# A change to a kernel

A Trainium2 kernel in raw Bass. Each change is traced through the code before it is run; then its result is given, and at the end why.

## The inputs

From the reference program:

~~~python
D_MODEL = 2048
BATCH = 1
SEQ = 256
DEPTH = 2
D_FOURIER = D_MODEL // 2
FOURIER_GROUPS = 8
FOURIER_GROUP_DIM = D_FOURIER // FOURIER_GROUPS
V_HEAD_DIM = 128
D_ATTN = D_MODEL // 2
N_HEADS = D_ATTN // V_HEAD_DIM
QK_NOPE_DIM = 128
QK_ROPE_DIM = 64
QK_HEAD_DIM = QK_NOPE_DIM + QK_ROPE_DIM
Q_LORA_RANK = D_MODEL // 4
KV_LORA_RANK = D_MODEL // 8
D_MIX = D_FOURIER + D_ATTN
IN_SPLITS = (D_FOURIER, D_FOURIER, Q_LORA_RANK, KV_LORA_RANK, QK_ROPE_DIM, D_ATTN)
D_IN = sum(IN_SPLITS)
ROPE_THETA = 10000.0
Q_BLOCK = 128
NORM_EPS = 1e-6
DEEPNORM_ALPHA = (2 * DEPTH) ** 0.25
DEEPNORM_BETA = (8 * DEPTH) ** -0.25
DEPTH_2 = 1
N_META = 16
POOL_WIDTH = D_MODEL // 2
POOL_WINDOWS = (2, 4, 8, 16)
N_POOL_GROUPS = len(POOL_WINDOWS)
POOL_GROUP_DIM = POOL_WIDTH // N_POOL_GROUPS
CONV_WIDTH = D_MODEL // 2
CONV_KERNEL = 31
D_FF = 4 * D_MODEL
IN_COLS = POOL_WIDTH + 2 * CONV_WIDTH + 2 * D_MODEL
RMS_EPS = 1e-6
LN_EPS = 1e-5
_drawn_inputs = setup_inputs
def setup_inputs(seed=0):
    out = dict(first_inputs(seed))
    for name, value in second_inputs(seed + 1).items():
        if name != "x":
            out[name + "_2"] = value
    return out
def setup_inputs(seed=0):
    import zlib
    import numpy as np
    out = dict(_drawn_inputs(seed))
    spreads = {}
    factors = {'b_ada': 6.314,
     'q_norm': 8.0,
     'w_q_b': 3.469,
     'kv_norm': 8.0,
     'b_dw_2': 3.34,
     'conv_ln_b_2': 6.497}
    for name, (base, spread) in spreads.items():
        noise = np.random.default_rng([zlib.crc32(name.encode()), seed]).standard_normal(out[name].shape)
        drawn = base * np.exp(spread * noise) if base else spread * noise
        out[name] = __import__('jax').numpy.asarray(drawn.astype(out[name].dtype))
    for name, factor in factors.items():
        out[name] = (out[name] * factor).astype(out[name].dtype)
    return out
~~~

## The kernel

This version passes the check below. Parts that the changes do not touch are left out, as marked.

~~~python
from contextlib import ExitStack, contextmanager
import numpy as np
import concourse.bass as bass
from concourse import mybir
F32 = mybir.dt.float32
F32R = mybir.dt.float32r
I32 = mybir.dt.int32
ALU = mybir.AluOpType
ACT = mybir.ActivationFunctionType
AX = mybir.AxisListType
P = 128
T = 256
META = 16
TM = T + META
D = 2048
KT = D // P
DEPTH = 2
HEADS = 8
GROUPS = 8
ROPE = 64
QT = 512 // P
CT = 256 // P
LAT = QT + CT + 1
# ... lines 24 to 26 left out
FF_BLOCKS = 8192 // D
ALPHA = (2 * DEPTH) ** 0.25
SM_SCALE = 1.0 / float(np.sqrt(192.0))
# ... lines 30 to 38 stand in the diff
B2_MIX = DEPTH * PER_LAYER
MIX = 5
B2_GRP = B2_MIX + MIX * CONV
# ... lines 42 to 44 left out
CHUNKS = B2_FF + 2 * KT * FF_BLOCKS
ADA = 3 * DEPTH * KT
ADA0 = 2 * KT
# ... lines 48 to 53 left out
for _name, _n in VECTORS:
    COL[_name] = NV
# ... lines 56 to 62 stand in the diff
    def link(self, ins, lag=0):
# ... lines 64 to 66 left out
        self.eng.wait_ge(self.sem, n if self.i is None else self.i * self.per + n)
    @contextmanager
    def loop(self, start, end, per):
        base = self.n
# ... lines 71 to 75 left out
def build(nc, stream, ada0, ada, vectors, rows, taps, consts, positions, x, meta, out):
    with ExitStack() as ctx:
        def sb(name, cols, dt=F32):
            return ctx.enter_context(nc.sbuf_tensor(name, [P, cols], dt))
        def sem(name):
            return ctx.enter_context(nc.semaphore(name))
        raw = sb("raw", RAW * CH)
        w_hi = sb("w_hi", 2 * CH, F32R)
        w_lo = sb("w_lo", 2 * CH, F32R)
        area = sb("area", 3 * CH)
# ... lines 86 to 94 left out
        rope = sb("rope", T)
        sc = sb("sc", 4 * T)
        ln = sb("ln", 64)
        rs = sb("rs", 2 * T)
        zs = sb("zs", T)
        th = sb("th", TM)
# ... lines 101 to 103 left out
        ones = sb("ones", P)
        csil = sb("csil", 2 * KT)
# ... lines 106 to 108 left out
        row = rs
        taps_w = rope[:, 0:TAPS * CONV]
        mu = grow[:, 0:T]
        ps = ctx.enter_context(nc.psum_tensor("ps", [P, 8 * 512], F32))
        def bank(b, a=0, n=T):
            return ps[:, b * 512 + a:b * 512 + a + n]
# ... lines 115 to 124 left out
        def out_bank(j, t):
            return ((6, 7), (0, 1))[j % 2][t]
# ... lines 127 to 141 left out
            return ln[:, 56 + 4 * t + j:56 + 4 * t + j + n]
# ... lines 143 to 151 stand in the diff
            return vec[:, bass.ds(COL[name] + i, n)]
# ... lines 153 to 156 left out
        dft_hi, dft_lo = st[:, 0:4 * T], st[:, 4 * T:8 * T]
        u_hi, u_lo = st[:, 8 * T:9 * T], st[:, 9 * T:10 * T]
# ... lines 159 to 163 left out
        cw_hi, cw_lo = y_hi[:, 8 * T:16 * T], y_lo[:, 8 * T:16 * T]
# ... lines 165 to 168 left out
        def a_tile(t, k, lo=META, n=T):
            return t[:, bass.ds(k * TM + lo, n)]
# ... lines 171 to 177 stand in the diff
        ada_landed = [sem("ada_landed0"), sem("ada_landed1")]
# ... lines 179 to 181 left out
        mod_ready = sem("mod_ready")
# ... lines 183 to 185 left out
        ones_set, c_tanh, c_ready = sem("ones_set"), sem("c_tanh"), sem("c_ready")
# ... lines 187 to 189 left out
        ln_var, ln_std = sem("ln_var"), sem("ln_std")
        tok_var, tok_std = sem("tok_var"), sem("tok_std")
        staged, tr_ps, fm_y, fm_hi, ln_lo = (sem(n) for n in ("staged", "tr_ps", "fm_y", "fm_hi", "ln_lo"))
        taps_in = sem("taps_in")
        grow_in, aff_in, aff_done = sem("grow_in"), sem("aff_in"), sem("aff_done")
        first_tok, z_done = sem("first_tok"), sem("z_done")
# ... lines 196 to 202 stand in the diff
        z_tanh, z_ready = sem("z_tanh"), sem("z_ready")
# ... lines 204 to 225 left out
        NORM = {n: i for i, n in enumerate(("meta", "lat0", "lat1", "conv"))}
# ... lines 227 to 229 left out
        block = ctx.enter_context(nc.Block())
# ... lines 231 to 265 stand in the diff
            sp.wait_ge(landed[0], 8 * (CHUNKS - 1))
            load(CHUNKS - 1, 0, False)
            for q in range(4):
                sp.wait_ge(y_out, 2 * q + 2)
# ... lines 270 to 273 left out
        def _(pool):
# ... lines 275 to 306 left out
            row(grow[:, :], R_MIX, grow_in)
            pool.wait_ge(wo_out, 8)
# ... lines 309 to 318 stand in the diff
            def a_ops(k):
                return a_tile(a_hi, k), a_tile(a_lo, k)
# ... lines 321 to 324 left out
            def half(g, h):
                pe.wait_ge(lo_ready, 2 * g + h + 1)
            def blocks(par, o, ops, ks, first, last, w0=0):
                for k in ks:
                    r = mm3(o, wb(par, w0 + k), ops(k), first and k == ks[0], last and k == ks[-1])
                return r
            def chunk(g, par, o, ops):
                half(g, 0)
                blocks(par, o, ops, range(8), True, False)
                half(g, 1)
                blocks(par, o, ops, range(8, 16), False, True).then_inc(weights_used, 1)
            def turn_tokens(n, q):
# ... lines 337 to 346 left out
                for i in range(4):
                    for t in range(2):
                        if n < 3:
                            src = staged_buf(q)[:, t * BLK + i * P:t * BLK + (i + 1) * P]
                        else:
# ... lines 352 to 357 stand in the diff
                        half(g + c, q // 2)
                    for k in range(4 * q, 4 * q + 4):
                        if k % 2 == 0:
                            pe.wait_ge(ln_lo, 8 * n + k // 2 + 1)
                        o = mm3(outs[c], wb((g + c) % 2, k), ops(k), k == 0, k == KT - 1)
                    if q == 3:
                        o.then_inc(weights_used, 1)
            def first_two(g, outs, ops, n):
                turn_tokens(n, 0)
                turn_tokens(n, 1)
                two_chunks(g, outs, ops, n, 0)
                turn_tokens(n, 2)
                two_chunks(g, outs, ops, n, 1)
                turn_tokens(n, 3)
                two_chunks(g, outs, ops, n, 2)
                two_chunks(g, outs, ops, n, 3)
# ... lines 374 to 407 left out
            def gate_sum(l):
# ... lines 409 to 411 left out
                for b in range(4):
# ... lines 413 to 487 stand in the diff
                        tile_, trig = j // 2, j % 2
                        at, rhs = tile_ * T + trig * P, (2 * trig + tile_) * T
# ... lines 490 to 527 stand in the diff
                        pe.wait_ge(z_ready, 16 * l + GROUPS)
# ... lines 529 to 550 left out
                def attend(h, first=False):
                    pe.wait_ge(pt_l, 8 * l + h + 1)
                    pe.wait_ge(v_l, 8 * l + h + 1)
                    if not first:
                        pe.wait_ge(y_mul, 16 * l + GROUPS + h)
                    for k in range(2):
                        o = mm3(bank(4), (vv_hi[:, k * P:(k + 1) * P], vv_lo[:, k * P:(k + 1) * P]),
                                (pt_hi[:, k * T:(k + 1) * T], pt_lo[:, k * T:(k + 1) * T]), k == 0, k == 1)
# ... lines 559 to 565 stand in the diff
                    half(g + 1, 0)
                    if first:
                        pe.wait_ge(y_mul, 16 * l + GROUPS)
                    else:
                        pe.wait_ge(z_ready, 16 * l + GROUPS + h)
# ... lines 571 to 596 left out
                for c in range(16):
# ... lines 598 to 600 left out
                    if c == 3:
# ... lines 602 to 608 stand in the diff
                        attend(HEADS - 1)
# ... lines 610 to 712 left out
                    up(f, i, b, False)
# ... lines 714 to 729 stand in the diff
                ac.activation(of, of, ACT.Sqrt).then_inc(ln_std, 1)
            def root(name, t, eps, n=1, scale=1.0):
# ... lines 732 to 737 left out
            def modulated(n, q):
                ac.wait_ge(tr_ps, 4 * n + q + 1)
                for i in range(4):
                    m = 4 * q + i
                    ac.activation(staged_buf(q)[:, i * T:(i + 1) * T], turned_tile(n, m), ACT.Identity,
                                  scale=mod[:, (2 * n + 1) * KT + m:(2 * n + 1) * KT + m + 1],
                                  bias=mod[:, 2 * n * KT + m:2 * n * KT + m + 1]).then_inc(fm_y, 1)
            def scaled(n, q, gain):
                ac.wait_ge(tr_ps, 4 * n + q + 1)
                for m in range(4 * q, 4 * q + 4):
                    ac.activation(a_tile(a_hi, m), turned_tile(n, m), ACT.Copy, scale=v(gain, m)).then_inc(fm_hi, 1)
            ac.wait_ge(vec_in, 16)
            ac.activation(csil[:, 0:KT], v("c", 0, KT), ACT.Tanh, scale=0.5).then_inc(c_tanh, 1)
            def take_row(r):
# ... lines 752 to 812 stand in the diff
                group(0, True)
                with ac.Fori(1, GROUPS // 2 + 1) as q:
# ... lines 815 to 871 left out
                if l == 0:
                    root("post0", 0, 1e-6)
                    after(g + 15, g + 15)
# ... lines 875 to 883 stand in the diff
# ... lines 884 to 1045 left out
            root("outb", 1, floor_(1), scale=1.0 / D)
# ... lines 1047 to 1065 stand in the diff
                return t.unsqueeze(1).to_broadcast([P, k, T])
            def tiles(t, k):
                return t.rearrange("p (k t) -> p k t", k=k)
            def add_ada(a, par):
                ve.wait_ge(ada_landed[par], 8 * (a - par) + (16 - 8 * ADA0))
                if not (isinstance(a, int) and a == ADA0):
                    ve.wait_ge(ada_step, a - ADA0)
                ve.scalar_tensor_tensor(out=ada_acc, in0=ada_ring[:, par * CH:(par + 1) * CH],
                                        scalar=csil[:, bass.ds(KT + a % KT, 1)], in1=ada_acc,
                                        op0=ALU.mult, op1=ALU.add).then_inc(ada_step, 1)
# ... lines 1076 to 1109 left out
            def stage(n, q):
                for t in range(2):
                    to = staged_buf(q)[:, t * BLK:(t + 1) * BLK]
                    if n < 2:
                        o = ve.tensor_scalar(to, xt(t, q), mean(t), rstd_(t), ALU.subtract, ALU.mult)
                    else:
                        o = ve.tensor_scalar(to, xt(t, q), rstd_(t), None, ALU.mult)
                    o.then_inc(staged, 1)
            def split_modulated(n, i):
# ... lines 1119 to 1122 left out
                sub_hi(two_tiles(a_lo, i), tiles(pair, 2), two_tiles(a_hi, i)).then_inc(ln_lo, 1)
            def split_scaled(n, i, gain):
                ve.wait_ge(fm_hi, 16 + KT * (n - 2) + 2 * i + 2)
                for m in (2 * i, 2 * i + 1):
                    o = ve.scalar_tensor_tensor(out=a_tile(a_lo, m), in0=turned_tile(n, m), scalar=v(gain, m),
# ... lines 1128 to 1134 stand in the diff
            ve.tensor_scalar(csil[:, KT:2 * KT], csil[:, KT:2 * KT], 0.5, None, ALU.mult).then_inc(c_ready, 1)
# ... lines 1136 to 1187 left out
            own.link(ve.tensor_scalar(rope[:, :], rope[:, :], sign, None, ALU.mult))
# ... lines 1189 to 1247 stand in the diff
                    if tiles_[0] == 0:
                        ve.wait_ge(ln_std, NORM[f"lat{l}"] + 1)
# ... lines 1250 to 1272 left out
                def gate(t, b):
                    ve.wait_ge(z_tanh, 16 * l + t + 1)
                    ve.scalar_tensor_tensor(out=zs[:, :], in0=th[:, 0:T], scalar=1.0, in1=bank(b),
                                            op0=ALU.add, op1=ALU.mult).then_inc(z_ready, 1)
                def after_ada(g, base, a, par, with_ada):
                    if with_ada:
# ... lines 1279 to 1307 stand in the diff
                sub_hi(kr_lo, bank(4), kr_hi).then_inc(kr_l, 1)
                ve.wait_ge(yf_ps, 8 * (l + 1))
                ve.wait_ge(z_ready, 16 * l + GROUPS)
# ... lines 1311 to 1315 left out
                def head(h, first, with_ada):
                    a = 2 * h + (A + KT + 2)
                    g, g0 = G + L_HEAD + 2 * h, G + L_HEAD
                    ve.wait_ge(q_h, 3 * (8 * l + h) + 1)
                    ve.tensor_tensor(sc[:, 3 * T:4 * T], bank(0, T), rope[:, :], ALU.mult).then_inc(qr_rot, 1)
                    sub_hi(qn_lo, bank(0), qn_hi).then_inc(q_l, 1)
                    ve.wait_ge(q_h, 3 * (8 * l + h) + 2)
                    sub_hi(kn_lo, bank(1), kn_hi).then_inc(q_l, 1)
                    ve.wait_ge(q_h, 3 * (8 * l + h) + 3)
# ... lines 1325 to 1334 stand in the diff
                        y_tile(GROUPS + h - 1, bank(4))
                        ve.wait_ge(y_mul, 16 * l + GROUPS + h)
# ... lines 1337 to 1403 left out
                if l == 0:
# ... lines 1405 to 1419 left out
                    for q in range(4):
                        split_modulated(1, 2 * q)
                        split_modulated(1, 2 * q + 1)
# ... lines 1423 to 1428 stand in the diff
                    centred(1)
# ... lines 1430 to 1665 left out
def by_tile(w):
    k, n = w.shape
    return w.reshape(k // P, P, n // P, P).transpose(2, 1, 0, 3).reshape(n // P, P, k)
def by_block(w):
    k, n = w.shape
    return w.reshape(k // (4 * P), 4, P, n // BLK, BLK).transpose(3, 0, 2, 1, 4).reshape(-1, P, 4 * BLK)
def padded(chunks):
    out = np.zeros((chunks.shape[0], P, CH), np.float32)
    out[:, :, :chunks.shape[2]] = chunks
    return out
def columns(a):
    return np.asarray(a).reshape(-1, P).T
def swap_halves(w):
    h = ROPE // 2
    return np.concatenate([w[..., h:], w[..., :h]], axis=-1)
# ... lines 1681 to 1683 left out
def weight_stream(i):
    parts = []
    cos_s, sin_s = dft(T)
    cos_c, sin_c = dft(P)
    seq = np.concatenate([t.reshape(2, P, T).transpose(1, 0, 2).reshape(P, 2 * T) for t in (cos_s, -sin_s)], axis=1)
    seq = seq.astype(np.float32)
    chan = np.concatenate([cos_c, sin_c], axis=1).astype(np.float32)
# ... lines 1691 to 1701 stand in the diff
        rp = np.concatenate([rp, swap_halves(rp)], axis=-1)
        head = np.concatenate([nope, rp, wkv[:, :, :, 0], wkv[:, :, :, 1]], axis=0)
        head = head.transpose(2, 1, 0, 3).reshape(HEADS, P, 12 * P)
        parts.append(np.stack([padded(head), by_tile(za)], axis=1).reshape(2 * HEADS, P, CH))
# ... lines 1706 to 1719 left out
    parts.append(np.concatenate([up, down.reshape(FF_BLOCKS, KT, P, CH)], axis=1).reshape(-1, P, CH))
    return np.concatenate(parts, axis=0)
# ... lines 1722 to 1729 left out
    ada0 = f32("w_ada")[0].reshape(4, 4, P, 3, 4, 512)[:, :, :, :2].transpose(4, 3, 0, 2, 1, 5)
    ada0 = ada0.reshape(ADA0, P, CH)
# ... lines 1732 to 1747 left out
    meta = f32("meta_2").reshape(META, KT, P).transpose(2, 1, 0).reshape(P, KT * META)
# ... lines 1749 to 1760 left out
~~~

## The check

Each version is built for the chip and then run in the instruction-level simulator with its race detector on. The run must end, and the outputs must be finite and agree with the reference within bounds. A version can fail by a data race, a semaphore race, a deadlock, NaN or inf, wrong values, a read of memory that it has not written, or a refusal by the build. The simulator fills memory that was never written with NaN and refuses most reads of bytes that still belong to an earlier tile.

## Change 1, to the kernel above

~~~diff
--- before.py
+++ after.py
@@ -30,9 +30,10 @@
 CH = 16 * P
 HALF = CH // 2
 RAW = 3
-L_DFT = LAT
-L_FMIX = LAT + 1
-L_FOUR = LAT + 2
+FIRST = 8
+L_FMIX = FIRST
+L_DFT = FIRST + 1
+L_FOUR = FIRST + 1
 L_HEAD = L_FOUR + 2 * GROUPS
 L_OUT = L_HEAD + 2 * HEADS
 PER_LAYER = L_OUT + KT
@@ -56,7 +57,11 @@
     NV += _n
 NC_ = 2 * P + 3
 BLK = 512
+CW_BANKS = (0, 2, 3, 1)
 R_GATE, R_LNG, R_LNB, R_MIX, R_MLP = 0, DEPTH, 2 * DEPTH, 3 * DEPTH, 3 * DEPTH + 1
+def slot_of(g):
+    o = g % PER_LAYER
+    return g % 2 if g >= B2_MIX else (o - (o > L_DFT)) % 2
 class Chain:
     def __init__(self, eng, sem):
         self.eng, self.sem, self.n, self.i, self.per = eng, sem, 0, None, 0
@@ -143,9 +148,9 @@
         def cn_buf(k):
             return (sc[:, 2 * T:3 * T], sc[:, 3 * T:4 * T], zs[:, :], th[:, 0:T])[k % 4]
         def ada0_slot(s):
-            return raw[:, 2 * CH:3 * CH] if s == 3 else area[:, s * CH:(s + 1) * CH]
+            return area[:, s * CH:(s + 1) * CH]
         def lat_ps(m):
-            return bank(4 + m % 3, m // 3 * T)
+            return bank(4 + m // 2, m % 2 * T)
         def grp_ps(m):
             return bank((0, 1, 5, 7)[m // 2], (m % 2) * T)
         def v(name, i, n=1):
@@ -171,7 +176,7 @@
         landed = [sem("landed0"), sem("landed1")]
         hi_ready, lo_ready = sem("hi_ready"), sem("lo_ready")
         weights_used = sem("weights_used")
-        ada0_landed = [sem(f"ada0_landed{i}") for i in range(4)]
+        ada0_landed = [sem(f"ada0_landed{i}") for i in range(3)]
         ada0_used = sem("ada0_used")
         row_in = sem("row_in")
         col_ps, col_in = sem("col_ps"), sem("col_in")
@@ -196,7 +201,7 @@
         x_new, x_sq = sem("x_new"), sem("x_sq")
         lat_sq, lat_acc, lat_stat = sem("lat_sq"), sem("lat_acc"), sem("lat_stat")
         lat_y, lat_h, lat_l = sem("lat_y"), sem("lat_h"), sem("lat_l")
-        cw_h, cw_l = sem("cw_h"), sem("cw_l")
+        cw_ps, cw_h, cw_l = sem("cw_ps"), sem("cw_h"), sem("cw_l")
         kr_rot, kr_sum, kr_h, kr_l = sem("kr_rot"), sem("kr_sum"), sem("kr_h"), sem("kr_l")
         u_h, u_l = sem("u_h"), sem("u_l")
         t_ps, t_h, t_l, yf_ps = sem("t_ps"), sem("t_h"), sem("t_l"), sem("yf_ps")
@@ -231,35 +236,32 @@
         @block.sync
         def _(sp):
             sp.dma_start(vec[:, :], vectors).then_inc(vec_in, 16)
-            for s in range(4):
-                sp.dma_start(ada0_slot(s), ada0[s]).then_inc(ada0_landed[s], 16)
+            for c in range(3):
+                sp.dma_start(ada0_slot(c), ada0[c]).then_inc(ada0_landed[c], 16)
             sp.dma_start(X[:, :].rearrange("p (t d) -> p t d", t=2), x.rearrange("(t p) d -> p t d", p=P))\
                 .then_inc(x_in, 16)
             sp.dma_start(con[:, :], consts).then_inc(small, 16)
             sp.dma_start(pos, positions).then_inc(small, 16)
             sp.dma_start(mt, meta).then_inc(small, 16)
             def load(g, par, waits):
-                if waits:
+                if waits and isinstance(g, int):
+                    if g >= RAW:
+                        sp.wait_ge(lo_ready, 2 * g - 2 * RAW + 2)
+                    sp.wait_ge(landed[par], 8 * (g - par))
+                elif waits:
                     split_before = sp.snap(sp.to_reg(2 * g - 2 * RAW + 2))
                     landed_before = sp.snap(sp.to_reg(8 * (g - par)))
                     sp.wait_ge(lo_ready, split_before)
                     sp.wait_ge(landed[par], landed_before)
                 sp.dma_start(raw[:, bass.ds((g % RAW) * CH, CH)],
                              stream[bass.ds(g, 1)].rearrange("a p n -> (a p) n")).then_inc(landed[par], 16)
-            load(0, 0, False)
-            load(1, 1, False)
-            with sp.Fori(1, ADA0 // 4) as i:
-                for s in range(4):
-                    sp.wait_ge(ada0_used, 4 * i + s - 3)
-                    sp.dma_start(ada0_slot(s), ada0[bass.ds(4 * i + s, 1)].rearrange("a p n -> (a p) n"))\
-                        .then_inc(ada0_landed[s], 16)
-            sp.wait_ge(landed[0], 16)
-            sp.wait_ge(ada0_used, ADA0)
-            load(2, 0, False)
-            sp.wait_ge(landed[1], 16)
-            sp.wait_ge(lo_ready, 2)
-            load(3, 1, False)
-            with sp.Fori(2, CHUNKS // 2) as i:
+            for c in range(3, ADA0):
+                sp.wait_ge(ada0_used, c - 2)
+                sp.dma_start(ada0_slot(c % 3), ada0[c]).then_inc(ada0_landed[c % 3], 16)
+                if c % 8 in (4, 6):
+                    g = c // 8 * 2 + (c % 8) // 6
+                    load(g, g % 2, g >= 2)
+            with sp.Fori(FIRST // 2, CHUNKS // 2) as i:
                 for par in range(2):
                     load(2 * i + par, par, True)
             sp.wait_ge(lo_ready, 2 * (CHUNKS - RAW))
@@ -309,10 +311,10 @@
             row(grow[:, :], R_MLP, grow_in)
         @block.tensor
         def _(pe):
-            def mm3(o, w, a, first, last):
-                pe.matmul(o, w[1], a[0], start=first, stop=False)
-                pe.matmul(o, w[0], a[1], start=False, stop=False)
-                return pe.matmul(o, w[0], a[0], start=False, stop=last)
+            def mm3(o, w, a, first, last, shared=False):
+                pe.matmul(o, w[1], a[0], start=first, stop=False, skip_group_check=shared)
+                pe.matmul(o, w[0], a[1], start=False, stop=False, skip_group_check=shared)
+                return pe.matmul(o, w[0], a[0], start=False, stop=last, skip_group_check=shared)
             def wb(par, k, n=P):
                 at = par * CH + k * P
                 return w_hi[:, at:at + n], w_lo[:, at:at + n]
@@ -352,6 +354,20 @@
                             src = X[:, t * D + (4 * q + i) * P:t * D + (4 * q + i + 1) * P]
                         o = pe.transpose(bank(turn_banks(n, q)[i // 2], i % 2 * T + t * P, P), src, ident)
                 o.then_inc(tr_ps, 1)
+            def piece(l, q, j, kk):
+                g, k = l * PER_LAYER + 2 * q + j, 4 * q + kk
+                if kk % 2 == 0:
+                    half(g, kk // 2)
+                    pe.wait_ge(ln_lo, 8 * l + k // 2 + 1)
+                for m in range(4):
+                    at = j * CH + kk * BLK + m * P
+                    o = mm3(lat_ps(4 * j + m), (w_hi[:, at:at + P], w_lo[:, at:at + P]), a_ops(k),
+                            k == 0 and m % 2 == 0, k == KT - 1, True)
+                if kk == 3:
+                    o.then_inc(weights_used, 1)
+            def quarter_of(l, q):
+                for p in range(8):
+                    piece(l, q, p // 4, p % 4)
             def two_chunks(g, outs, ops, n, q):
                 for c in range(2):
                     if q % 2 == 0:
@@ -413,75 +429,88 @@
                     o = pe.matmul(bank(4 + b, 0, BLK), ones[:, :], ada_acc[:, b * BLK:(b + 1) * BLK],
                                   start=True, stop=True)
                 o.then_inc(ada_summed, 1)
-            def ada_row(r):
-                if r >= 2:
-                    pe.wait_ge(row_in, r - 1)
-                for s in range(4):
-                    pe.wait_ge(ada0_landed[s], 16 * r + 16)
-                    w = ada0_slot(s)
-                    for k in range(4):
-                        c = KT + 4 * s + k
-                        o = pe.matmul(ps[32 * k:32 * k + 1, (6 + r % 2) * 512:(7 + r % 2) * 512], csil[:, c:c + 1],
-                                      w[:, k * 512:(k + 1) * 512], start=s == 0, stop=s == 3)
-                    o.then_inc(ada0_used, 1)
+            def ada_chunk(c):
+                r, s = divmod(c, 4)
+                if r and s == 0:
+                    pe.wait_ge(row_in, r)
+                pe.wait_ge(ada0_landed[c % 3], 16 * (c // 3 + 1))
+                for k in range(4):
+                    at = KT + 4 * s + k
+                    o = pe.matmul(ps[32 * k:32 * k + 1, 2 * 512:3 * 512], csil[:, at:at + 1],
+                                  ada0_slot(c % 3)[:, k * 512:(k + 1) * 512], start=s == 0, stop=s == 3)
+                o.then_inc(ada0_used, 1)
             def turn_row(r):
                 pe.wait_ge(row_in, r + 1)
                 if r == 0:
                     pe.wait_ge(quarter_set, 1)
-                if r >= 4:
-                    pe.wait_ge(col_in, r // 2 - 1)
+                if r >= 2 and r % 2 == 0:
+                    pe.wait_ge(col_in, r // 2)
                 for t in range(4):
-                    o = pe.matmul(bank(2 + r // 2 % 2, 4 * (r % 2) + t, 1), row[:, t * P:(t + 1) * P],
+                    o = pe.matmul(bank(3, 4 * (r % 2) + t, 1), row[:, t * P:(t + 1) * P],
                                   quarter, start=True, stop=True)
                 o.then_inc(col_ps, 1)
             pe.wait_ge(ones_set, 1)
             pe.wait_ge(c_ready, 1)
-            for r in range(ADA0 // 4):
-                ada_row(r)
-                if r:
-                    turn_row(r - 1)
-                if r == 1:
+            for c in range(ADA0):
+                ada_chunk(c)
+                if c % 4 == 0 and c:
+                    turn_row(c // 4 - 1)
+                if c == 5:
                     pe.wait_ge(m_sq, 1)
                     pe.matmul(bank(5, 0, META), ones[:, :], zs[:, 0:META], start=True, stop=True)\
                         .then_inc(m_acc, 1)
-                if r == 2:
-                    pe.wait_ge(ln_var, NORM["meta"] + 1)
-                    turn_tokens(0, 0)
-                if r in (4, 6):
-                    turn_tokens(0, r // 2 - 1)
-                    two_chunks(0, (lat_ps(0), lat_ps(1)), a_ops, 0, r // 2 - 2)
-            turn_tokens(0, 3)
+                if c % 8 == 7:
+                    turn_tokens(0, c // 8)
+                if c >= 10:
+                    n = c - 10
+                    if n == 0:
+                        pe.wait_ge(ln_var, NORM["meta"] + 1)
+                    piece(0, n // 8, n % 8 // 4, n % 4)
+            piece(0, 2, 1, 2)
             turn_row(ADA0 // 4 - 1)
-            two_chunks(0, (lat_ps(0), lat_ps(1)), a_ops, 0, 2)
-            two_chunks(0, (lat_ps(0), lat_ps(1)), a_ops, 0, 3)
+            piece(0, 2, 1, 3)
+            quarter_of(0, 3)
             for l in range(DEPTH):
                 G = l * PER_LAYER
                 if l:
-                    first_two(G, (lat_ps(0), lat_ps(1)), a_ops, 1)
-                for m in range(2, LAT - 1):
-                    if m >= 3:
-                        pe.wait_ge(lat_sq, 6 * l + m - 2)
-                    chunk(G + m, (G + m) % 2, lat_ps(m), a_ops)
-                if l:
-                    pe.wait_ge(mod_ready, 3)
-                chunk(G + LAT - 1, (G + LAT - 1) % 2, bank(7), a_ops)
-                pe.wait_ge(lat_acc, 6 * (l + 1))
-                pe.matmul(bank(3, 0, 2 * T), ones[:, :], sc[:, 0:2 * T], start=True, stop=True)\
-                    .then_inc(lat_stat, 1)
-                pe.wait_ge(lo_ready, 2 * (G + L_DFT) + 2)
-                pe.wait_ge(weights_used, G + L_DFT)
-                pe.nop().then_inc(weights_used, 1)
+                    turn_tokens(1, 0)
+                    turn_tokens(1, 1)
+                    quarter_of(1, 0)
+                    for q in range(1, 4):
+                        if q < 3:
+                            turn_tokens(1, q + 1)
+                        quarter_of(1, q)
                 g = G + L_FMIX
                 half(g, 0)
                 half(g, 1)
-                pe.wait_ge(kr_rot, l + 1)
-                for j, b in enumerate((0, 1, 2, 7)):
-                    o = mm3(bank(b, 0, 512), wb(g % 2, 8 + j // 2), wb(g % 2, 4 * (j % 2), 512), True, True)
-                o.then_inc(weights_used, 1)
+                for j, b in enumerate(CW_BANKS):
+                    o = mm3(bank(b, 0, 512), wb(0, 8 + j // 2), wb(0, 4 * (j % 2), 512), True, True)
+                    o.then_inc(cw_ps, 1)
+                pe.wait_ge(cw_ps, 4 * (l + 1))
+                pe.nop().then_inc(weights_used, 1)
+                pe.nop().then_inc(weights_used, 1)
+                g = G + L_FOUR + 1
+                pe.wait_ge(cw_l, 4 * l + 2)
+                half(g, 0)
+                blocks(slot_of(g), bank(2), a_ops, range(8), True, False)
+                pe.wait_ge(lat_acc, 6 * (l + 1))
+                pe.wait_ge(cw_l, 4 * l + 4)
+                pe.matmul(bank(1, 0, 2 * T), ones[:, :], sc[:, 0:2 * T], start=True, stop=True)\
+                    .then_inc(lat_stat, 1)
+                half(g, 1)
+                blocks(slot_of(g), bank(2), a_ops, range(8, 16), False, True).then_inc(weights_used, 1)
+                def to_tokens(q):
+                    pe.wait_ge(u_l, 8 * l + q + 1)
+                    for j in range(2):
+                        o = mm3(bank(3, j * T), (u_hi[:, j * P:(j + 1) * P], u_lo[:, j * P:(j + 1) * P]),
+                                (cw_hi[:, bass.ds(q * T, T)], cw_lo[:, bass.ds(q * T, T)]), True, True)
+                    o.then_inc(t_ps, 1)
+                to_tokens(0)
                 def seq_dft(q, first):
                     pe.wait_ge(t_l, 8 * l + q + 1)
                     if first:
-                        pe.wait_ge(cw_l, 4 * l + 3)
+                        pe.wait_ge(lo_ready, 2 * (G + L_DFT) + 2)
+                        pe.wait_ge(z_ready, 16 * l + 1)
                     else:
                         pe.wait_ge(y_mul, 16 * l + q)
                     for j in range(4):
@@ -490,38 +519,27 @@
                         o = mm3(bank(2), (t_hi[:, at:at + P], t_lo[:, at:at + P]),
                                 (dft_hi[:, rhs:rhs + T], dft_lo[:, rhs:rhs + T]), j == 0, j == 3)
                     o.then_inc(yf_ps, 1)
-                def group(q, first, second=False):
+                def group(q, second=False):
                     g = G + L_FOUR + 2 * q
-                    g0 = G + L_FOUR
-                    if first:
-                        pe.wait_ge(cw_l, 4 * l + 1)
-                    chunk(g, g0 % 2, bank(0), a_ops)
-                    if first:
-                        pe.wait_ge(cw_l, 4 * l + 2)
-                    else:
-                        seq_dft(q - 1, second)
-                        pe.wait_ge(z_ready, 16 * l + q)
-                    chunk(g + 1, (g0 + 1) % 2, bank(1), a_ops)
-                    pe.wait_ge(u_l, 8 * l + q + 1)
-                    if first:
-                        pe.wait_ge(cw_l, 4 * (l + 1))
+                    g0 = slot_of(G + L_FOUR + 2)
+                    chunk(g, g0, bank(0), a_ops)
+                    seq_dft(q - 1, second)
+                    if second:
                         pe.wait_ge(ln_var, NORM[f"lat{l}"] + 1)
-                    for j in range(2):
-                        o = mm3(bank(3, j * T), (u_hi[:, j * P:(j + 1) * P], u_lo[:, j * P:(j + 1) * P]),
-                                (cw_hi[:, bass.ds(q * T, T)], cw_lo[:, bass.ds(q * T, T)]), True, True)
-                    o.then_inc(t_ps, 1)
-                group(0, True)
-                group(1, False, True)
+                    pe.wait_ge(z_ready, 16 * l + q)
+                    chunk(g + 1, 1 - g0, bank(1), a_ops)
+                    to_tokens(q)
+                group(1, True)
                 with pe.Fori(2, GROUPS - 1) as q:
-                    group(q, False)
+                    group(q)
                 gate_sum(l)
-                group(GROUPS - 1, False)
+                group(GROUPS - 1)
                 pe.wait_ge(lat_l, 6 * (l + 1))
                 pe.wait_ge(mod_ready, 3 * l + 1)
                 pe.matmul(bank(4), pairs, sc[:, 3 * T:4 * T], start=True, stop=True).then_inc(kr_sum, 1)
                 def project(h, first):
                     g = G + L_HEAD + 2 * h
-                    par = (G + L_HEAD) % 2
+                    par = slot_of(G + L_HEAD)
                     half(g, 0)
                     if first:
                         pe.wait_ge(lat_l, 6 * (l + 1))
@@ -559,7 +577,7 @@
                     o.then_inc(o_ps, 1)
                 def head(h, first, second=False):
                     g = G + L_HEAD + 2 * h
-                    par = (G + L_HEAD + 1) % 2
+                    par = slot_of(G + L_HEAD + 1)
                     project(h, first)
                     if first:
                         seq_dft(GROUPS - 1, False)
@@ -602,7 +620,7 @@
                         pe.wait_ge(y_l, 16 * (l + 1))
                     if c == 0:
                         pe.wait_ge(y_l, 16 * l + 12)
-                    token_chunk(g + c, (g + c) % 2, q, (out_bank(j, 0), out_bank(j, 1)), y_tok, c == 15)
+                    token_chunk(g + c, slot_of(g + c), q, (out_bank(j, 0), out_bank(j, 1)), y_tok, c == 15)
                     if c == 0:
                         turn(HEADS - 1)
                     if c == 1:
@@ -714,16 +732,16 @@
             down(f, False, True)
         @block.scalar
         def _(ac):
-            def split(g, par, dft=False):
+            def split(g, par, slot, dft=False, used=None):
                 ac.wait_ge(landed[par], 8 * (g - par) + 16)
                 if not (isinstance(g, int) and g < 2):
-                    ac.wait_ge(weights_used, g - 1)
+                    ac.wait_ge(weights_used, g - 1 if used is None else used)
                 n = HALF // 2 if dft else HALF
                 for h in range(2):
-                    to = dft_hi[:, h * n:(h + 1) * n] if dft else w_hi[:, par * CH + h * n:par * CH + (h + 1) * n]
+                    to = dft_hi[:, h * n:(h + 1) * n] if dft else w_hi[:, slot * CH + h * n:slot * CH + (h + 1) * n]
                     ac.copy(to, raw[:, bass.ds((g % RAW) * CH + h * n, n)]).then_inc(hi_ready, 1)
             def after(g, base):
-                split(g + 2, base % 2)
+                split(g + 2, base % 2, slot_of(base + 2))
             def rstd(name, n=T):
                 ac.wait_ge(ln_var, NORM[name] + 1)
                 of = meta_rs if name == "meta" else rs[:, 0:n]
@@ -752,61 +770,75 @@
                 ac.wait_ge(ada0_used, 4 * r + 4)
                 if r:
                     ac.wait_ge(col_ps, r)
-                ac.copy(row[:, :], ps[:, (6 + r % 2) * 512:(7 + r % 2) * 512]).then_inc(row_in, 1)
+                ac.copy(row[:, :], bank(2, 0, 512)).then_inc(row_in, 1)
             take_row(0)
             root("pre0", 0, 1e-6, 2)
-            take_row(1)
             rstd("meta")
             ac.wait_ge(am_y, 1)
             ac.copy(a_hi[:, :].rearrange("p (k t) -> p k t", k=KT)[:, :, 0:META],
                     mt.rearrange("p (k t) -> p k t", k=KT)).then_inc(am_h, 1)
+            take_row(1)
             ac.wait_ge(rope_arg, 1)
             ac.activation(rope[:, :], zs[:, :], ACT.Sin).then_inc(rope_sin, 1)
-            split(0, 0)
-            split(1, 1)
-            for r in range(2, ADA0 // 4):
-                take_row(r)
-                if r % 2 == 0:
-                    ac.wait_ge(col_in, r // 2)
-                    modulated(0, r // 2 - 1)
-            ac.wait_ge(col_in, 4)
-            modulated(0, 3)
+            split(0, 0, 0)
+            for q in range(4):
+                if q:
+                    take_row(2 * q)
+                    split(2 * q, 0, 0)
+                    take_row(2 * q + 1)
+                ac.wait_ge(col_in, q + 1)
+                modulated(0, q)
+                split(2 * q + 1, 1, 1)
             for l in range(DEPTH):
                 G = l * PER_LAYER
-                for m in range(LAT):
-                    ac.wait_ge(weights_used, G + m + 1)
-                    if m < QT + CT:
-                        if m:
-                            ac.wait_ge(lat_acc, 6 * l + m)
-                        ac.activation(sc[:, 2 * T:3 * T], lat_ps(m),
-                                      ACT.Square).then_inc(lat_sq, 1)
-                    split(G + m + 2, (G + m) % 2, dft=m + 2 == L_DFT)
-                ac.wait_ge(weights_used, G + L_DFT + 1)
-                after(G + L_DFT, G + L_DFT)
-                ac.wait_ge(weights_used, G + L_FMIX + 1)
+                if l:
+                    ac.wait_ge(mod_ready, 3)
+                    modulated(1, 0)
+                    modulated(1, 1)
+                    for q in range(1, 4):
+                        for j in range(2):
+                            g = G + 2 * q + j
+                            split(g, g % 2, slot_of(g))
+                        if q < 3:
+                            modulated(1, q + 1)
+                g = G + L_FMIX
+                split(g, g % 2, 0)
+                ac.wait_ge(weights_used, G + FIRST)
+                ac.copy(u_hi, lat_ps(LAT)).then_inc(u_h, 1)
+                def lat_square(m):
+                    if m:
+                        ac.wait_ge(lat_acc, 6 * l + m)
+                    ac.activation(sc[:, 2 * T:3 * T], lat_ps(m), ACT.Square).then_inc(lat_sq, 1)
                 def cw(j):
-                    b, trig, g4 = (0, 1, 2, 7)[j], j // 2, j % 2
+                    b, trig, g4 = CW_BANKS[j], j // 2, j % 2
+                    ac.wait_ge(cw_ps, 4 * l + j + 1)
                     to = cw_hi[:, g4 * 4 * T:(g4 + 1) * 4 * T].rearrange("p (g c) -> p g c", g=4)
                     ac.copy(to[:, :, trig * P:(trig + 1) * P],
                             bank(b, 0, 512).rearrange("p (g c) -> p g c", g=4)).then_inc(cw_h, 1)
+                lat_square(0)
+                lat_square(1)
                 cw(0)
                 cw(1)
-                after(G + L_FMIX, G + L_FMIX)
+                split(G + L_DFT, (G + L_DFT) % 2, None, True, G + FIRST)
+                split(G + L_DFT + 1, (G + L_DFT + 1) % 2, 1, used=G + FIRST)
                 cw(2)
                 cw(3)
+                for m in range(2, QT + CT):
+                    lat_square(m)
+                split(G + L_DFT + 2, (G + L_DFT) % 2, 0)
                 rstd(f"lat{l}", 2 * T)
                 def y_part(t):
                     ac.wait_ge(y_mul, 16 * l + t + 1)
                     ac.copy(y_hi[:, bass.ds(t * T, T)], sc[:, 2 * T:3 * T]).then_inc(y_h, 1)
                 def group(q, first):
-                    g, g0 = G + L_FOUR + 2 * q, G + L_FOUR
-                    ac.wait_ge(weights_used, g + 1)
-                    ac.copy(u_hi, bank(0)).then_inc(u_h, 1)
-                    after(g, g0)
+                    g, g0 = G + L_FOUR + 2 * q, G + L_FOUR + 2
                     if not first:
+                        ac.wait_ge(weights_used, g + 1)
+                        ac.copy(u_hi, bank(0)).then_inc(u_h, 1)
+                        after(g, g0)
                         y_part(q - 1)
                     ac.wait_ge(weights_used, g + 2)
-                    ac.activation(th[:, 0:T], bank(1), ACT.Tanh, scale=0.5).then_inc(z_tanh, 1)
+                    ac.activation(th[:, 0:T], bank(2 if first else 1), ACT.Tanh, scale=0.5).then_inc(z_tanh, 1)
                     after(g + 1, g0 + 1)
                     ac.wait_ge(t_ps, 8 * l + q + 1)
                     ac.copy(t_hi, bank(3, 0, 2 * T)).then_inc(t_h, 1)
@@ -875,9 +907,6 @@
                     root("post0b", 1, 1e-6)
                     root("pre1", 0, 1e-6)
                     root("pre1b", 1, 1e-6)
-                    ac.wait_ge(mod_ready, 3)
-                    for q in range(4):
-                        modulated(1, q)
                 else:
                     root("post1", 0, 1e-6)
                     after(g + 15, g + 15)
@@ -1047,19 +1076,19 @@
         @block.vector
         def _(ve):
             own = Chain(ve, dve)
-            def split(g, par, dft=False, halves=range(2)):
+            def split(g, slot, dft=False, halves=range(2)):
                 n = HALF // 2 if dft else HALF
                 for h in halves:
                     ve.wait_ge(hi_ready, 2 * g + h + 1)
                     if dft:
                         to, hi = dft_lo[:, h * n:(h + 1) * n], dft_hi[:, h * n:(h + 1) * n]
                     else:
-                        s = slice(par * CH + h * n, par * CH + (h + 1) * n)
+                        s = slice(slot * CH + h * n, slot * CH + (h + 1) * n)
                         to, hi = w_lo[:, s], w_hi[:, s]
                     ve.tensor_tensor(to, raw[:, bass.ds((g % RAW) * CH + h * n, n)], hi.bitcast(F32),
                                      ALU.subtract).then_inc(lo_ready, 1)
             def after(g, base):
-                split(g + 2, base % 2)
+                split(g + 2, slot_of(base + 2))
             def sub_hi(out_, exact, hi):
                 return ve.tensor_tensor(out_, exact, hi.bitcast(F32), ALU.subtract)
             def over_tokens(t, k):
@@ -1128,7 +1157,7 @@
                                                 in1=a_tile(a_hi, m).bitcast(F32), op0=ALU.mult, op1=ALU.subtract)
                 o.then_inc(ln_lo, 1)
             ve.memset(ones[:, :], 1.0)
-            ve.memset(ps[:, 6 * 512:8 * 512], 0.0).then_inc(ones_set, 1)
+            ve.memset(bank(2, 0, 512), 0.0).then_inc(ones_set, 1)
             ve.wait_ge(c_tanh, 1)
             own.link(ve.scalar_tensor_tensor(out=csil[:, KT:2 * KT], in0=csil[:, 0:KT], scalar=1.0,
                                              in1=v("c", 0, KT), op0=ALU.add, op1=ALU.mult))
@@ -1189,59 +1218,63 @@
             ve.wait_ge(am_h, 1)
             lo3, hi3 = (t[:, :].rearrange("p (k t) -> p k t", k=KT)[:, :, 0:META] for t in (a_lo, a_hi))
             sub_hi(lo3, mt.rearrange("p (k t) -> p k t", k=KT), hi3).then_inc(am_l, 1)
-            split(0, 0)
-            split(1, 1)
             def read_mod0(q):
                 ve.wait_ge(col_ps, 2 * q + 2)
                 for third in range(2):
                     ve_mod = mod[:, KT * third + 4 * q:KT * third + 4 * q + 4]
-                    o = ve.scalar_tensor_tensor(out=ve_mod, in0=bank(2 + q % 2, 4 * third, 4),
+                    o = ve.scalar_tensor_tensor(out=ve_mod, in0=bank(3, 4 * third, 4),
                                                 scalar=float(third), in1=v("b_ada", KT * third + 4 * q, 4),
                                                 op0=ALU.add, op1=ALU.add)
                 o.then_inc(col_in, 1)
             ve.wait_ge(tok_var, TOK["pre0"] + 1)
             invert("pre0", 0, 2)
             stage(0, 0)
+            stage(0, 1)
             for q in range(4):
+                split(2 * q, 0)
                 read_mod0(q)
                 split_modulated(0, 2 * q)
                 split_modulated(0, 2 * q + 1)
-                if q < 3:
-                    stage(0, q + 1)
-            ve.wait_ge(ada0_used, ADA0)
+                split(2 * q + 1, 1)
+                if q < 2:
+                    ve.wait_ge(ln_lo, 2 * q + 2)
+                    stage(0, q + 2)
             clear_ada(2)
             for l in range(DEPTH):
                 G = l * PER_LAYER
                 A = (2 + 3 * l) * KT
-                for m in range(LAT):
-                    if m < QT + CT:
-                        ve.wait_ge(lat_sq, 6 * l + m + 1)
-                        acc = sc[:, 0:T] if m < QT else sc[:, T:2 * T]
-                        if m:
-                            ve.wait_ge(lat_acc, 6 * l + m)
-                        if m in (0, QT):
-                            ve.tensor_copy(acc, sc[:, 2 * T:3 * T]).then_inc(lat_acc, 1)
-                        else:
-                            ve.tensor_tensor(acc, acc, sc[:, 2 * T:3 * T], ALU.add).then_inc(lat_acc, 1)
+                split(G + L_FMIX, 0)
+                ve.wait_ge(u_h, 8 * l + 1)
+                sub_hi(u_lo, lat_ps(LAT), u_hi).then_inc(u_l, 1)
+                ve.tensor_tensor(sc[:, 3 * T:4 * T], lat_ps(LAT - 1), rope[:, :], ALU.mult).then_inc(kr_rot, 1)
+                def lat_add(m):
+                    ve.wait_ge(lat_sq, 6 * l + m + 1)
+                    acc = sc[:, 0:T] if m < QT else sc[:, T:2 * T]
+                    if m:
+                        ve.wait_ge(lat_acc, 6 * l + m)
+                    if m in (0, QT):
+                        ve.tensor_copy(acc, sc[:, 2 * T:3 * T]).then_inc(lat_acc, 1)
                     else:
-                        ve.wait_ge(weights_used, G + m + 1)
-                        ve.tensor_tensor(sc[:, 3 * T:4 * T], bank(7), rope[:, :], ALU.mult).then_inc(kr_rot, 1)
-                    split(G + m + 2, (G + m) % 2, dft=m + 2 == L_DFT)
-                    add_ada(A + m, (A + m) % 2)
-                after(G + L_DFT, G + L_DFT)
-                ve.wait_ge(lat_stat, l + 1)
-                rs_parts = [(rs[:, 0:T], bank(3), QT * P), (rs[:, T:2 * T], bank(3, T), CT * P)]
+                        ve.tensor_tensor(acc, acc, sc[:, 2 * T:3 * T], ALU.add).then_inc(lat_acc, 1)
                 def cw(j):
-                    b, trig, g4 = (0, 1, 2, 7)[j], j // 2, j % 2
+                    b, trig, g4 = CW_BANKS[j], j // 2, j % 2
                     to, hi = (t[:, g4 * 4 * T:(g4 + 1) * 4 * T].rearrange("p (g c) -> p g c", g=4)
                               [:, :, trig * P:(trig + 1) * P] for t in (cw_lo, cw_hi))
                     ve.wait_ge(cw_h, 4 * l + j + 1)
                     sub_hi(to, bank(b, 0, 512).rearrange("p (g c) -> p g c", g=4), hi).then_inc(cw_l, 1)
+                lat_add(0)
+                lat_add(1)
                 cw(0)
                 cw(1)
-                after(G + L_FMIX, G + L_FMIX)
+                split(G + L_DFT, None, True)
+                split(G + L_DFT + 1, 1)
                 cw(2)
                 cw(3)
+                for m in range(2, QT + CT):
+                    lat_add(m)
+                split(G + L_DFT + 2, 0)
+                ve.wait_ge(lat_stat, l + 1)
+                rs_parts = [(rs[:, 0:T], bank(1), QT * P), (rs[:, T:2 * T], bank(1, T), CT * P)]
                 for (part, whole, count), o in zip(rs_parts, (own.link, lambda ins: ins.then_inc(ln_var, 1))):
                     o(ve.tensor_scalar(part, whole, 1.0 / count, 1e-6, ALU.mult, ALU.add))
                 def latents(tiles_):
@@ -1279,29 +1312,33 @@
                         add_ada(a, par)
                     after(g, base)
                 def group(q, first, adds=2, late=False):
-                    a0 = A + (2 if late else LAT)
+                    a0 = A + 3 if not late else A + 2
                     a = 2 * q + a0
-                    g, g0 = G + L_FOUR + 2 * q, G + L_FOUR
-                    ve.wait_ge(u_h, 8 * l + q + 1)
-                    sub_hi(u_lo, bank(0), u_hi).then_inc(u_l, 1)
-                    after_ada(g, g0, a, a0 % 2, adds > 0)
+                    g, g0 = G + L_FOUR + 2 * q, G + L_FOUR + 2
                     if not first:
+                        ve.wait_ge(u_h, 8 * l + q + 1)
+                        sub_hi(u_lo, bank(0), u_hi).then_inc(u_l, 1)
+                        after_ada(g, g0, a, a0 % 2, adds > 0)
                         ve.wait_ge(yf_ps, 8 * l + q)
                         ve.wait_ge(z_ready, 16 * l + q)
                         y_tile(q - 1, bank(2))
                         y_rest(q - 1)
-                    gate(q, 1)
+                    gate(q, 2 if first else 1)
+                    if first:
+                        add_ada(a, a0 % 2)
                     after_ada(g + 1, g0 + 1, a + 1, (a0 + 1) % 2, adds > 1)
                     ve.wait_ge(t_h, 8 * l + q + 1)
                     sub_hi(t_lo, bank(3, 0, 2 * T), t_hi).then_inc(t_l, 1)
+                for a in range(3):
+                    add_ada(A + a, a % 2)
                 group(0, True)
                 with ve.Fori(1, GROUPS // 2) as q:
                     group(q, False)
-                group(GROUPS // 2, False, 1)
+                group(GROUPS // 2, False)
                 latents(range(3))
-                group(GROUPS // 2 + 1, False, 0)
+                group(GROUPS // 2 + 1, False)
                 latents(range(3, QT + CT))
-                group(GROUPS // 2 + 2, False, 0)
+                group(GROUPS // 2 + 2, False, 1)
                 read_gate(l)
                 group(GROUPS - 1, False, 2 if l == 0 else 0, late=True)
                 ve.wait_ge(kr_h, l + 1)
@@ -1325,10 +1362,10 @@
                     sub_hi(qr_lo, sc[:, 3 * T:4 * T], qr_hi).then_inc(q_l, 1)
                     if with_ada:
                         add_ada(a, 0)
-                    split(g + 2, g0 % 2, halves=(0,))
+                    split(g + 2, slot_of(g0), halves=(0,))
                     if not first:
                         turned(h - 1)
-                    split(g + 2, g0 % 2, halves=(1,))
+                    split(g + 2, slot_of(g0), halves=(1,))
                     if not first:
                         ve.wait_ge(o_ps, 8 * l + h)
                         ve.wait_ge(z_ready, 16 * l + GROUPS + h)
@@ -1423,6 +1460,9 @@
                         if q < 2:
                             ve.wait_ge(ln_lo, 8 + 2 * q + 2)
                             stage(1, q + 2)
+                        if q:
+                            for j in range(2):
+                                split(PER_LAYER + 2 * q + j, j)
                 else:
                     for j in range(4):
                         shifted(0, j).then_inc(x_new, 1)
@@ -1691,11 +1731,12 @@
     for l in range(DEPTH):
         w = np.asarray(i["w_in"][l])
         u, z, cq, ckv, kr, za = np.split(w, np.cumsum([1024, 1024, 512, 256, ROPE]), axis=1)
-        parts.append(by_tile(np.concatenate([cq, ckv, kr, swap_halves(kr)], axis=1)))
-        parts.append(padded(seq[None]))
+        early = by_block(np.concatenate([cq, ckv, kr, swap_halves(kr), u[:, :P]], axis=1))
+        parts.append(early.reshape(2, 4, P, CH).transpose(1, 0, 2, 3).reshape(FIRST, P, CH))
         fm = np.asarray(i["w_fmix"][l]).transpose(1, 0, 2).reshape(P, GROUPS * P)
         parts.append(padded(np.concatenate([fm, chan], axis=1)[None]))
-        parts.append(np.stack([by_tile(u), by_tile(z)], axis=1).reshape(2 * GROUPS, P, CH))
+        parts.append(padded(seq[None]))
+        parts.append(np.stack([by_tile(u), by_tile(z)], axis=1).reshape(2 * GROUPS, P, CH)[1:])
         wq = np.asarray(i["w_q_b"][l]).reshape(QT, P, HEADS, P + ROPE)
         wkv = np.asarray(i["w_kv_b"][l]).reshape(CT, P, HEADS, 2, P)
         nope, rp = wq[..., :P], wq[..., P:]
~~~

### Trace

1. Hunks in order.
 - Constants: the latent chunks become 8 blocks (FIRST = 8); L_FMIX = 8, L_DFT = 9, L_FOUR = 9, so the first FOUR chunk (u group 0) is dropped, and L_FOUR+1 = 10 is z group 0. `slot_of` gives the w_hi/w_lo slot.
 - `ada0_slot` has 3 slots in `area`; `lat_ps(m)` is bank 4 + m//2; `cw_ps` is added.
 - SP: ada0 and the first 8 chunks are interleaved, statically.
 - PE: `piece`, `ada_chunk` in bank 2, `turn_row` in bank 3, cw banks (0,2,3,1), lat_stat in bank 1, z0 in bank 2, `to_tokens`.
 - ACT: `split` gains slot and used; order of take_row, split, modulated, lat_square, cw.
 - DVE: matching order; memset of bank 2; add_ada redistributed.
 - Layer 1: modulated(1) and the splits move. Host: the stream is reordered.

2. Chunk counts. The old layout had LAT = 7 chunks, DFT 7, FMIX 8, FOUR 9, HEAD 25. The new one has 8 + FMIX + DFT + 15 = 25, and L_HEAD = 9 + 16 = 25. PER_LAYER stays 25 + 16 + 16 = 57, which is odd. Host: `early` concatenates 512+256+64+64+128 = 1024 columns; by_block gives (2 column blocks × 4 row groups), then reshape(2,4).transpose gives index 2q + j. `piece` uses g = 2q + j and w at kk*BLK + m*P, with lat_ps(4j+m). The stream matches. LAT = 7: lat_ps(6) is the kr pair and lat_ps(7) is u0. These agree with `lat_ps(LAT - 1)` and `lat_ps(LAT)`.

3. slot_of. With o < 9 it gives o%2; at o = 9 (DFT) it gives 1, unused; at o = 10 it gives 1; at o = 11, 0; at o = 25, 0; at o = 56, 1. Layer 1 starts at o = 0, slot 0, g = 57. For g >= B2_MIX = 114, g%2. The last layer-1 chunk, o = 56, has slot 1; g = 114 has slot 0. Alternation holds. In layer 1, `piece` takes the weight slot as j; g = 57+2q+j has o = 2q+j, so slot j. FMIX at o = 8 is slot 0, and `wb(0, ...)` matches.

4. Do the ACT splits cover every chunk once, in order? Layer 0: split(0), then q=0: split(1); q=1: split(2), split(3); up to split(7). Then FMIX 8, DFT 9, 10, 11. group(0, first) does only after(g+1) with g = 9, so chunk 12. group(1): after(11) = 13, after(12) = 14. The seventh: after(23), after(24) = 25, 26. For layer 1 the preceding tail must split 57 and 58: `after(g + 15, g + 15)` with g = L_OUT = 41 gives 58. The loop then does q in 1..3, so 59..64. Agreed. DVE: split(0..7), then 8, 9, 10, 11, and group(0) does after_ada(g+1) = 12. `split(PER_LAYER + 2*q + j, j)` for q >= 1 is printed inside the q loop. Agreed.

5. The hi_ready order is ACT order and lo_ready is DVE order, both in chunk order, so these counts hold. DFT halves count two as well.

6. weights_used. The ACT wait is g-1 for chunk g, meaning chunks 0..g-2 are used. At pieces each `kk == 3` increments by one, in order 2q, 2q+1. After 8 chunks it is G+8. FMIX split waits weights_used G+7: chunk 6 used, slot 0 free. PE order then is FMIX (four cw), then wait cw_ps, and two nops raise it to G+10. DFT split has used G+8 and writes dft_hi in `st`; chunk 10 to slot 1 has used G+8, and chunk 7 used slot 1, so it is free. Chunk 11 into slot 0 waits default g-1 = G+10, so FMIX is done. The nops follow `wait_ge(cw_ps, 4*(l+1))`, so the matmuls are complete. Chunk 12 in slot 1 waits G+11, the z0 chunk's increment. Agreed.

7. Does dft_hi alias something still in use? `st` holds dft_hi, u_hi (8T:9T), u_lo. `staged_buf(q)` is on left-out lines. In layer 0, stage(0,2) and stage(0,3) are read by turn_tokens, finished before the pieces; the DFT split follows used G+8, which PE reaches after all turning. ACT's `modulated` writes staged_buf(q) (reads PSUM); DVE split_modulated reads it. DVE finished split_modulated before ln_lo, which PE waited on. u_hi copy follows weights_used G+FIRST likewise. So any overlay with staging is ordered. In layer 1 the previous use of dft_hi under that name is layer 0's seq_dft, finished long before.

8. PSUM in the startup. Bank 2: ada_row rows; bank 3: turn_row; bank 5: meta sum at c = 5; banks 4..7: pieces from c = 10; turn_tokens at c = 7, 15, 23, 31 uses turn_banks (left out). Layer-0 piece writing starts at c = 10 in banks 4, 5. Which banks turn_banks(0, q) gives is unseen; once the pieces run, only bank pairs outside 2..7 are free, namely 0 and 1, so a turn of q = 1 would need the earlier q = 0 read if that used them too. turn_banks is on left-out lines 115 to 124, unchanged, and in the old code lat_ps(0), lat_ps(1) (banks 4, 5) were live while turn_tokens(0, 1..3) ran, with ada rows in 6, 7 and turn_row in 2, 3. So the old banks were 0 and 1 too, as nothing else was free. The same for n = 1: first_two ran turn 2 while lat_ps(0), lat_ps(1) were live in banks 4, 5. For n = 1 the set might be other banks, such as 0..3 or 6, 7.

9. Test n = 1: in layer 1 the new code turns 0, 1, then quarter_of(1,0) writes banks 4..7, then turns 2 and 3. If turn_banks(1, q) alternates (0,1) and (2,3), no clash; with (6,7) there would be one. The lines are left out. The left-out wait lines of turn_tokens (337 to 346) are likewise unseen. The old lat_ps used banks 4, 5 alone in first_two, so 6, 7 cannot be ruled out. The change touched none of these lines, which leaves it open.

10. Accumulation in a shared bank: `k == 0 and m % 2 == 0` starts only the first group per bank; the second, m odd, has start False and lands on clear bits, at disjoint columns. The start clears the whole bank, and the odd group's first matmul overwrites. The first mm of mm3 carries start. This is the idiom the Trainium skill gives under PSUM for two groups sharing a bank.
 Bank 5: the meta sum at c = 5 sits in bank 5; pieces start it at c = 10 after `ln_var` NORM["meta"], meaning DVE read it. Good.

11. ada rows in one bank: row r's first chunk waits `row_in >= r`, so row r-1 was copied. Each row has four column tiles at partitions 32k, each with start on s == 0, in separate quadrants. The memset of bank 2 covers the other partitions, read by `ac.copy(row, bank(2))`. PE waits ones_set. The four column tiles use the same row group, allowed within a bank.
 take_row(r) waits ada0_used 4r+4 and col_ps r (so row buffer turned). turn_row(r) is called at c = 4(r+1), after ada_chunk(c), which itself waits row_in r+1. Does take_row(1) precede need? No cycle: take_row(1) waits col_ps 1, given by turn_row(0) after ada_chunk(4).

12. Bank 3 turn_row: pair q writes columns 0..7; `r >= 2 and r % 2 == 0` waits col_in r//2. r = 1 follows r = 0 with no reader between, as read_mod0 waits col_ps 2q+2. Good. The last, turn_row(7), runs after c = 31. Bank 2 then is next written by cw(1) on FMIX; its last reader is take_row(7), before turn_row(7) via row_in 8. Bank 3 last read is read_mod0(3), before ln_lo of q = 3, which PE waits on in quarter_of(0,3). Good.

13. Deadlock by hand at startup. PE at c = 10 runs piece(0,0,0,0): needs lo_ready 1, ln_lo 1. ln_lo 1 needs read_mod0(0), col_ps 2 = turn_row(1) at c = 8, fine. It also needs modulated(0,0): tr_ps 1 at c = 7 and col_in 1. DVE order: stage(0,0), stage(0,1), split(0), read_mod0(0). ACT: split(0) waits landed[0] 16. SP load(0) occurs at c = 4, after ada0_used 2. Good. ACT q=1: take_row(2) needs ada0_used 12 (c = 11, which precedes piece 1), split(2) needs weights_used 1.
 piece n = 3 (c = 13) finishes chunk 0; needs ln_lo 2. weights_used 1 arrives then. Chunk 1 pieces n = 4..7 at c = 14..17. Before that, ada_chunk(12) waits row_in 3: take_row(2), needing col_ps 2. Good. At c = 12 turn_row(2) waits row_in 3, col_in 1. At c = 15 turn_tokens(0,1): staged done. ada_chunk(16) waits row_in 4: take_row(3), after split(2), which needs landed[0] 32 and weights_used 1 (c = 13). load(2) is at SP c = 12, ada0_used 10, no RAW wait since g < 3, landed[0] 16. Good. take_row(3) needs ada0_used 16 (c = 15), col_ps 3. Good.
 split(3): ACT after modulated(0,1), weights_used 2 at c = 17. take_row(4) follows split(3): needs col_ps 4 (turn_row(3), c = 16). ada_chunk(20) waits row_in 5, fine. c = 18: piece n = 8, g = 2, lo_ready 5, ln_lo 3: col_in 2 from col_ps 4. fine. split(4) needs weights_used 3 at n = 11, c = 21. take_row(5) after split(4); ada_chunk(24) waits row_in 6. load(4) at SP c = 20 waits lo_ready 2*4-4 = 4, chunk 1 split: early. load(3) at c = 14: lo_ready 2, raw slot 0. Good. c = 25: n = 15 closes chunk 3; split(5) needs 4. q=3: take_row(6) ada0_used 28 (c = 27), split(6) weights_used 5 at n = 19, c = 29, take_row(7). c = 28 waits row_in 7, take_row(6) follows modulated(0,2), split(5). Good. load(7): c = 30, since 30 % 8 = 6 and g = 3*2+1 = 7. All of 0..7 load.

14. n runs to 21, c = 31: piece(0, 21//8 = 2, 21%8//4 = 1, 1). Then the two lines give (2,1,2) and (2,1,3). All 24 are covered. Good. At c = 26, n = 16 needs ln_lo 5, stage(0,2) waits ln_lo 2, then turn at c = 23. stage(0,3) waits ln_lo 4. The DVE executes it after split(3), which needs hi_ready 8 at c = 17. Fine.

15. load in Fori: `waits and isinstance(g, int)` falls through for registers. SP's Fori begins 4..; landed counts follow parity. The two parities are per-semaphore serial waits, fine. ada0_landed per slot: reload of slot c%3 waits ada0_used c-2, so chunk c-3 is done. Does area collide with another early use? Old slots 0..2 also sat in `area`, and raw slot 2 is no longer ada. ada_acc or ada_ring may be in `area`, but clear_ada(2) used to sit behind `ve.wait_ge(ada0_used, ADA0)`, which is removed. DVE reached it after ln_lo work of q = 3: read_mod0(3) waited col_ps 8, that is turn_row(7), after all ada chunks, so the order is still carried.

16. cw stage. Bank 0: u of turning, bank 2, 3, 1. cw copies wait cw_ps per j. Bank 2 is cw(1); z0 matmuls into bank 2 wait `cw_l 4l+2`, DVE having read bank 2, with ACT before it. Bank 1 (cw(3)) is overwritten by lat_stat after `cw_l 4l+4`. Bank 3 (cw(2)) is overwritten by to_tokens(0), later. Chunk G+11 writes bank 0 after cw(0). cw_hi sits in y_hi[8T:16T]: in layer 1, last readers are layer 0's output matmuls, complete. In layer 0 none.
 Deadlock: PE z0 half 0 needs lo_ready of chunk 10: ACT splits it after cw(1), DVE after cw(1). lat_acc 6 needs lat_squares 2..5, after cw(3). No cycle.

17. Bank 2 next: seq_dft(0) waits z_ready 16l+1, after gate(0, 2) read bank 2. The ACT Tanh read precedes it. Then y_tile(0) reads bank 2. Bank 1: lat_stat read by DVE as rs_parts; group(1) waits ln_var lat before chunk z1 into bank 1. Only `second` waits, fine. rstd then ACT. z_ready 16l+q protects bank 1 thereafter. Bank 0: u1 group chunk 11 waits nothing for group(2), but the u_l wait in to_tokens(1) covers it.
 Banks 4..7: gate_sum writes 4+b before group 7; lat_ps(0..5) read by `latents(range(3))` after group 4 and `latents(range(3,6))` after group 5. Bank 7's kr pair read by kr_rot; u0 via u_l. ACT's latent reads precede. gate_sum waits at left-out 409-411 presumably for adds; the old lat_ps used 4..6 and bank 7 equally.

18. sc[:, 2T:3T]: y_part buffer vs lat squares, ordered through lat_acc. sc[3T:4T] kr_rot is written by DVE in place of bank 7; PE's pairs wait uses kr_rot earlier? `pe.wait_ge(kr_rot, l+1)` was removed. PE's `pe.matmul(bank(4), pairs, sc[:, 3*T:4*T])` now waits lat_l 6(l+1), whose increments come later on DVE than kr_rot. DVE same-engine completion is in order, since that queue is strict FIFO; but visibility follows through the semaphore of a later op. PE also waited u_l, ln_var, t_l. In the race detector a later DVE completion suffices if it models in-order completion.
 cn_buf uses sc[3T:4T] for k % 4 = 1, conv only.

19. add_ada counting. Layer 0: A+0..2 in three, group 0 adds A+3 (a0 = A+3, a = 2q+a0 = A+3, and a+1 = A+4), groups 1..5: A+5..A+14, group 6 with adds = 1: A+15. Total 16, completing KT. Parity: a0 % 2 with A even is 1; add_ada(a, 1) for A+3. Good. late: a0 = A+2, q = 7: A+16, A+17. Heads start at A+KT+2 = A+18. Continuous. Old: 7 + 8 (q 0..3) + 1 = 16. Agreed. ada_landed loads depend on ada_step in pool, unchanged.

20. Layer 1 LN. modulated(1,0..3) on ACT: `ac.wait_ge(mod_ready, 3)`, then 0, 1, then splits of 59, 60, then modulated 2. PE: turn 0, turn 1, quarter 0, turn 2 ordered before quarter 1. DVE: q = 0 split_modulated, stage(1,2); q = 1: split_modulated(1, 2..3), wait ln_lo 12, stage(1,3), split(59), split(60). split(59) needs ACT weights_used 58: PE quarter 0 chunk 57 done: needs ln_lo 10, no dependence on later. PE turn 1 waits staged, fine. turn_tokens(1,2) needs staged 2 written by DVE after q = 0; good. Quarter 1 waits lo_ready of chunk 59. modulated(1,2) waits tr_ps 7, PE after quarter 0. DVE q = 2 waits fm_y. No cycle.
 PE removed `mod_ready 3` before bank(7) chunk: bank 7 held the layer-1 scale sums. Now PE pieces write banks 4..7 in layer 1 after ln_lo 9, which needs modulated(1,0), which waited mod_ready 3, then fm_y. So it is carried.

21. Weighing. Every printed count, slot and bank agrees and no printed line leaves an access open. The riskiest new access is pieces writing banks 4 to 7 while turns of n = 1 use unseen turn_banks; the closing line for the layer-0 case is `pe.wait_ge(ln_lo, 8 * l + k // 2 + 1)`, and the layer-1 banks are unprinted. If a fault exists, a race is the likeliest kind. The forecast is a pass.

Verdict before the run: it passes the check (chance of passing: 71 in 100).

### Result

The version passed the check. It also gave the right result on a Trainium2 chip.

## Why change 1 passed

A near version read memory that it had not written, or went out of bounds:

~~~text
RuntimeError: Attempt to read data for psum tensor ps (id: 1) accessed memory that's partially uninitialized
~~~

From that version to this one:

~~~diff
--- before.py
+++ after.py
@@ -1158,5 +1158,5 @@
                 o.then_inc(ln_lo, 1)
             ve.memset(ones[:, :], 1.0)
-            ve.memset(ps[:, 6 * 512:8 * 512], 0.0).then_inc(ones_set, 1)
+            ve.memset(bank(2, 0, 512), 0.0).then_inc(ones_set, 1)
             ve.wait_ge(c_tanh, 1)
             own.link(ve.scalar_tensor_tensor(out=csil[:, KT:2 * KT], in0=csil[:, 0:KT], scalar=1.0,
@@ -1238,4 +1238,5 @@
                 split(2 * q + 1, 1)
                 if q < 2:
+                    ve.wait_ge(ln_lo, 2 * q + 2)
                     stage(0, q + 2)
             clear_ada(2)
~~~

The easiest place to break is the move of the ada rows from banks 6 and 7 to bank 2. Each `ada_chunk` matmul has a one-column stationary `csil[:, at:at + 1]`, so it writes one partition, `ps[32 * k:32 * k + 1, 2 * 512:3 * 512]`. Four of 128 partitions are written. `take_row` then does `ac.copy(row[:, :], bank(2, 0, 512))` over all 128.

The other 124 partitions get their data from `ve.memset(bank(2, 0, 512), 0.0).then_inc(ones_set, 1)`. PE waits `pe.wait_ge(ones_set, 1)` before its first chunk and ACT waits `ada0_used`, so the zeros precede both.

The near version still cleared `ps[:, 6 * 512:8 * 512]`, where the kernel before change 1 kept its rows and copied them from; there that memset covered the whole read. With the rows in bank 2 the copy met unwritten partitions. The message says tensor `ps` is "partially uninitialized" without naming the reader; `take_row(0)` is likely.

The deciding rule, that a read such as this `ac.copy` from PSUM must find every byte written, comes from the check and the message. The near version's chip behaviour was not run. The added `ln_lo` wait before `stage` is not what this message shows.

The trace in hindsight. The forecast was right. Step 11 decided the near fault: "The memset of bank 2 covers the other partitions" is true.

Step 8 is false in "were live while turn_tokens(0, 1..3) ran". In the old loop `turn_tokens(0, 1)` ran at r = 4 before the first `two_chunks`, so `lat_ps(0)` and `lat_ps(1)` were live only during turns 2 and 3. Its inference of banks 0 and 1 thus does not cover q = 1.

Step 7 is false in "finished before the pieces": the pieces begin at c = 10, while `turn_tokens(0, 2)` and `turn_tokens(0, 3)` run at c = 23 and c = 31. Its conclusion stands on its other ground, that PE reaches `weights_used` G+8 only after all the turns.

Steps 8, 9 and 21 rest on `turn_banks`, left out; the pass settles that its banks do not clash with the pieces in this run. Step 17 guesses at the unseen waits of `gate_sum`. Step 14 used the added `ln_lo` wait only to look for a deadlock; step 13 does not mention it.

To carry over. When a partly written PSUM row moves to another bank and is copied out over all partitions, check that the memset covering the unwritten partitions moved to the same bank and is ordered before the copy.
